# Attention, recurrent layer and two gated feed-forward layers with a final norm

A Trainium2 kernel in Tile, and a series of changes to it. Each change is traced through the code, then its result is given.

Tokens are kept feature-major in three column groups of widths 384, 384 and 288, and `drive` walks a list of steps for an attention phase, an FFN phase, a recurrent phase and a second FFN phase. Weight products are formed on the PE from high and low F32R halves by `mm3`, and the FFNs use a seven-product block scheme twice; the operands of the second use pass through DRAM. Each norm adds eight squares into an `acc` tile; `rms` sums over features with the PE and takes the power on GpSimd, and `spread` broadcasts the result. Large activations live in eighteen named slots handed out by `Slots`, weights in `wslots`, and small tiles rotate in tags such as `xs`, `acc` and `raw`. PE and SP keep the order of the code, and Tile makes the semaphores that order the engines.

## The inputs

The reference program's inputs, by name, type and shape:

~~~text
x_prompt: float32 [1, 1024, 1024]
x_sample: float32 [8, 4, 1024]
cache_k: float32 [1, 8, 128, 4, 64]
cache_v: float32 [1, 8, 128, 4, 64]
state_conv: float32 [1, 8, 3, 1024]
state_h: float32 [1, 8, 1024]
attn_norm: float32 [1, 1024]
w_qkv: float32 [1, 1024, 1536]
w_attn_out: float32 [1, 1024, 1024]
attn_sinks: float32 [1, 16]
rec_norm: float32 [1, 1024]
w_rec_in: float32 [1, 1024, 2048]
conv_w: float32 [1, 4, 1024]
conv_b: float32 [1, 1024]
w_rgate: float32 [1, 4, 256, 256]
b_rgate: float32 [1, 1024]
w_igate: float32 [1, 4, 256, 256]
b_igate: float32 [1, 1024]
lru_lambda: float32 [1, 1024]
w_rec_out: float32 [1, 1024, 1024]
ffn_norm: float32 [2, 1024]
w_ffn_in: float32 [2, 1024, 5632]
w_ffn_out: float32 [2, 2816, 1024]
final_norm: float32 [1024]
~~~

## The kernel

This version passes the check below. Parts that the changes do not touch are left out, as marked.

~~~python
from contextlib import ExitStack
import concourse.bass as bass
import concourse.tile as tile
from concourse import mybir
F32 = mybir.dt.float32
F32R = mybir.dt.float32r
AF = mybir.ActivationFunctionType
OP = mybir.AluOpType
PSUM = bass.MemoryType.PSUM
P = 128
D = 1024
KB = D // P
FF = 2816
NF = FF // P
HD = 64
NH = 16
NKV = 4
SEQ = 1024
NB = SEQ // P
DB, DS = 8, 4
NS = DB * DS
EPS = 1e-6
BIG = -1e33
OFF = [0, 384, 768]
WID = [384, 384, 288]
NT = 3
NV = 6
VW = 192
NRAW = 2
NSLOT = 18
MAN = {mybir.EngineType.PE, mybir.EngineType.SP}
WMAX = 384
WARM = 20
NP0 = 1
PRI = 60
NSH = 4
POOLED = [(), (3, 7), (2, 5)]
SQUARES = [["vggggggg", "vvvvvvvv"], ["vggggggg", "vvvvgggv", "vggggvvv"]]
VEC = {}
_o = 0
for _n, _w in (("attn_norm", 8), ("ffn0", 8), ("rec_norm", 8), ("ffn1", 8), ("final", 8),
               ("cw0", 8), ("cw1", 8), ("cw2", 8), ("cw3", 8), ("cb", 8), ("brg", 8), ("big", 8),
               ("lam", 8), ("sc", 192), ("sh", 64)):
    VEC[_n] = _o
    _o += _w
NVEC = _o
GAP = None
QSC, DIST, SSINK = 0, 8, 264
NCONST = 264
class Slots:
    def __init__(self, names):
        self.free = list(names)
    def get(self):
        return self.free.pop(0)
    def put(self, s):
        self.free.append(s)
class Weight:
    def __init__(self, src, ext=False):
        self.src, self.ext, self.t, self.slot, self.raw = src, ext, None, None, None
    def prep(self, k, early=False):
        nc = k.nc
        ok = [s for s in k.wslots.free if self.ext or s[0] is k.gw]
        if not ok:
            return False
        self.slot = ok[0]
        k.wslots.free.remove(self.slot)
        raw = self.raw = k.gw.tile([P, 1024], F32, name=k.nm("raw"), tag="raw", bufs=NRAW)
        nc.sync.dma_start(raw, self.src)
        self.t = self.slot[0].tile([P, 2, 1024], F32R, name=k.nm("w"), tag=self.slot[1])
        nc.scalar.activation(self.t[:, 0, :], raw, AF.Copy)
        if early:
            k.early.append((self.t, raw))
        else:
            nc.vector.tensor_tensor(self.t[:, 1, :], raw, self.t[:, 0, :].bitcast(F32), OP.subtract)
        return True
    def free(self, k):
        k.wslots.put(self.slot)
class Sums:
    def __init__(self, pair):
        self.pair, self.t, self.slots = pair, None, None
    def prep(self, k):
        nc = k.nc
        if len(k.wslots.free) < 2:
            return False
        self.slots = [k.wslots.get(), k.wslots.get()]
        tt = nc.vector.tensor_tensor
        g, u = (w.raw for w in self.pair)
        c, d = self.t = [s[0].tile([P, 2, 1024], F32R, name=k.nm("w"), tag=s[1]) for s in self.slots]
        lo, hi = slice(0, 512), slice(512, 1024)
        tt(u[:, hi], u[:, lo], u[:, hi], OP.add)
        tt(u[:, lo], g[:, lo], u[:, lo], OP.subtract)
        nc.scalar.activation(c[:, 0, :], u, AF.Copy)
        tt(g[:, lo], u[:, hi], g[:, lo], OP.subtract)
        tt(g[:, hi], g[:, hi], g[:, lo], OP.subtract)
        nc.scalar.activation(d[:, 0, :], g, AF.Copy)
        tt(c[:, 1, :], u, c[:, 0, :].bitcast(F32), OP.subtract)
        tt(d[:, 1, :], g, d[:, 0, :].bitcast(F32), OP.subtract)
        return True
    def free(self, k):
        for s in self.slots:
            k.wslots.put(s)
class Part:
    def __init__(self):
        self.t, self.slot = None, None
    def fill(self, k, raw):
        nc, pin = k.nc, k.tc.keep_in_program_order if k.pinned else lambda x: x
        self.slot = k.wslots.get()
        self.t = self.slot[0].tile([P, 2, 1024], F32R, name=k.nm("w"), tag=self.slot[1])
        pin(nc.scalar.activation(self.t[:, 0, :], raw, AF.Copy))
        pin(nc.vector.tensor_tensor(self.t[:, 1, :], raw, self.t[:, 0, :].bitcast(F32), OP.subtract))
    def free(self, k):
        k.wslots.put(self.slot)
class Mixed:
    def __init__(self, src):
        self.src, self.w, self.s = src, Part(), Part()
    def load(self, k):
        self.raw = k.gw.tile([P, 1024], F32, name=k.nm("raw"), tag="raw", bufs=NRAW)
        k.nc.sync.dma_start(self.raw, self.src)
    def parts(self, k):
        self.w.fill(k, self.raw)
        a, b, c, d = (self.raw[:, i * 256:(i + 1) * 256] for i in range(4))
# ... lines 122 to 125 left out
        tt(b, b, a, OP.subtract)
    def sums(self, k):
        self.s.fill(k, self.raw)
class Whole:
    def __init__(self, src):
        self.src, self.w = src, Part()
    load = Mixed.load
    def parts(self, k):
        self.w.fill(k, self.raw)
    def sums(self, k):
        pass
class Gate:
    def __init__(self):
        self.t, self.open = None, False
    def prep(self, k):
        return self.open
class Operand:
    def __init__(self, src, W, slots):
        self.src, self.W, self.slots, self.t, self.slot = src, W, slots, None, None
    def prep(self, k):
        ok = [x for x in self.slots if x[1].free]
        if not ok:
            return False
        self.pool, self.home = ok[0]
        self.slot = self.home.get()
        t = self.pool().tile([P, 2, 2, WMAX], F32, name=k.nm("o"), tag=self.slot)
        k.nc.sync.dma_start(t[:, :, :, :self.W], self.src())
        self.t = t.bitcast(F32R)
        return True
    def free(self, k):
        self.home.put(self.slot)
class Item:
    def __init__(self, fn, needs=(), frees=None, order=None, mid=()):
        self.fn, self.needs, self.mid = fn, list(needs), mid
        self.order = self.needs if order is None else list(order)
        self.frees = self.needs if frees is None else list(frees)
        self.halves = [self]
# ... lines 163 to 190 left out
class Kern:
    def __init__(self, tc, I, O):
        self.tc, self.nc, self.I, self.O = tc, tc.nc, I, O
        self.uid = 0
    def nm(self, s):
        self.uid += 1
        return f"{s}_{self.uid}"
    def act_tile(self, shape, dt, name):
        s = self.slots.get()
        return self.gp.tile(shape, dt, name=self.nm(name), tag=s), s
    def freeall(self, xs):
        for x in xs:
            self.slots.put(x[1])
    def bank(self, kind="mm"):
        return self.psp.tile([P, 512], F32, name=self.nm(kind), tag=kind, bufs=self.psb[kind])
    def tmp(self, shape, tag, dt=F32, bufs=2):
        return self.tp.tile(shape, dt, name=self.nm(tag), tag=tag, bufs=bufs)
    def prep_next(self, early=True):
        assert self.todo.pop(0).prep(self, early)
    def early_lows(self):
        for i in range(2):
            w, raw = self.early[i]
            for h in range(2):
                c = slice(h * 512, h * 512 + 512)
                self.nc.gpsimd.tensor_tensor(w[:, 1, c], raw[:, c], w[:, 0, c].bitcast(F32), OP.subtract)
    def drive(self, items):
# ... lines 217 to 221 left out
        for it in items:
# ... lines 223 to 226 left out
            else:
# ... lines 228 to 236 left out
                if post:
                    post()
    def mm3(self, out, wh, wl, xh, xl, first, last, more=False):
        mm = lambda *a, **k: self.nc.tensor.matmul(*a, skip_group_check=more, **k)
        mm(out, wh, xh, start=first, stop=False)
        mm(out, wh, xl, start=False, stop=False)
        mm(out, wl, xh, start=False, stop=last)
    def proj(self, w, xs, W):
        ps = self.bank()
        for kb in range(KB):
            self.proj_part(ps, w, xs, W, kb)
        return ps
    def proj_item(self, w, xs, W, fin):
        box = []
        def part(t, h):
            if h == 0:
                box.append(self.bank())
            for kb in range(4 * h, 4 * h + 4):
                self.proj_part(box[0], t, xs(), W, kb)
            if h:
                return fin(box.pop())
        it = Item(lambda t: part(t, 0) or part(t, 1), [w])
        it.halves = [Item(lambda t: part(t, 0), [w], []), Item(lambda t: part(t, 1), [w])]
        return it
    def proj_part(self, ps, w, xs, W, kb):
        x = xs[kb // 2][0]
        c = kb % 2
        self.mm3(ps[:, :W], w[:, 0, kb * P:(kb + 1) * P], w[:, 1, kb * P:(kb + 1) * P],
                 x[:, c, 0, :W], x[:, c, 1, :W], kb == 0, kb == KB - 1)
    def xview(self, t, kb):
        return self.xt[t][kb // 4][0][:, kb % 4, :WID[t]]
    def split(self, hi, lo, src, scale=None):
        nc = self.nc
        if scale is None:
            nc.scalar.activation(hi, src, AF.Copy)
            nc.vector.tensor_tensor(lo, src, hi.bitcast(F32), OP.subtract)
        else:
            nc.scalar.activation(hi, src, AF.Copy, scale=scale)
            nc.vector.scalar_tensor_tensor(lo, src, scale, hi.bitcast(F32), op0=OP.mult, op1=OP.subtract)
    def square(self, t, kb, to="v"):
        nc = self.nc
        W = WID[t]
        if t not in self.acc:
            self.acc[t] = self.gt.tile([P, WMAX], F32, name=self.nm("acc"), tag="acc", bufs=2)
            if W < WMAX:
                nc.gpsimd.memset(self.acc[t][:, W:WMAX], 0.0)
            nc.scalar.activation(self.acc[t][:, :W], self.xview(t, kb), AF.Square)
        else:
            if self.ring:
                sq = self.ring[0]
                self.ring = self.ring[1:] + [sq]
            else:
                sq = self.gt.tile([P, WMAX], F32, name=self.nm("sq"), tag="xs", bufs=2)
            nc.scalar.activation(sq[:, :W], self.xview(t, kb), AF.Square)
            e = nc.gpsimd if to == "g" else nc.vector
            e.tensor_tensor(self.acc[t][:, :W], self.acc[t][:, :W], sq[:, :W], OP.add)
    def rms(self, t):
        nc = self.nc
        mm = nc.tensor.matmul
        ps = self.bank()
        for b in range(3):
            mm(ps[:, WMAX + b:WMAX + b + 1], self.acc[t][:, b * P:(b + 1) * P], self.ones[:, 0:1], start=True, stop=True)
        del self.acc[t]
        col = self.gt.tile([P, 2, 3], F32, name=self.nm("rc"), tag="rc", bufs=2)
        with self.tc.high_priority(PRI):
            nc.vector.tensor_scalar(col[:, 0, :], ps[:, WMAX:WMAX + 3], 1.0 / D, EPS, op0=OP.mult, op1=OP.add)
            nc.gpsimd.tensor_tensor(col[:, 1, :], col[:, 0, :], self.mhalf, OP.pow)
        self.col[t] = col
    def spread(self, t, direct):
        nc = self.nc
        W = WID[t]
        mm = nc.tensor.matmul
        ps = self.bank()
        for b in range(3):
            o, n = b * P, min(P, W - b * P)
            mm(ps[:, o:o + n], self.col[t][:, 1, b:b + 1].to_broadcast([P, P]), self.ident[:, :n], start=True, stop=True)
        self.rp[t] = ps
        if direct:
            self.rs[t] = ps
            return
        rs = self.gt.tile([P, WMAX], F32, name=self.nm("rs"), tag="rs", bufs=2)
        nc.scalar.activation(rs[:, :W], ps[:, :W], AF.Copy)
        self.rs[t] = rs
    def gcol(self, name, kb):
        return self.vec[:, VEC[name] + kb:VEC[name] + kb + 1]
    def norm_steps(self, t, gname, drop=False, direct=False):
        nc = self.nc
        W = WID[t]
        aside = gname[:3] == "ffn"
        def start():
            if aside:
                for i in range(2):
                    nc.sync.dma_start(self.xd[t][:, 4 * i:4 * i + 4, :], self.xt[t][i][0][:, :, :W])
            self.rms(t)
        def apply(kb):
            if kb == 0:
                self.xn[t] = []
            if kb % 2 == 0:
                self.xn[t].append(self.act_tile([P, 2, 2, WMAX], F32R, "xn"))
            o = self.xn[t][-1][0]
            x = self.xview(t, kb)
            y = x if aside else self.gt.tile([P, WMAX], F32, name=self.nm("xs"), tag="xs", bufs=2)[:, :W]
            nc.vector.scalar_tensor_tensor(y, x, self.gcol(gname, kb), self.rs[t][:, :W], op0=OP.mult, op1=OP.mult)
            self.split(o[:, kb % 2, 0, :W], o[:, kb % 2, 1, :W], y)
            if (drop or aside and t == 2) and kb % 4 == 3:
                self.freeall([self.xt[t][kb // 4]])
        return [GAP, start, GAP, lambda: self.spread(t, direct)] + [lambda kb=kb: apply(kb) for kb in range(KB)]
# ... lines 344 to 350 left out
    def lead_square(self, kb):
        self.square(0, kb)
        if kb % 4 == 3:
            self.freeall([self.xt[0][kb // 4]])
    def load_x(self, t):
        self.xt[t] = [self.act_tile([P, 4, WMAX], F32, "x") for _ in range(2)]
        for kb in range(0, KB, 2):
            self.x_piece(t, kb, 2)
    def x_piece(self, t, kb, n):
        self.nc.sync.dma_start(self.xt[t][kb // 4][0][:, kb % 4:kb % 4 + n, :WID[t]], self.I[f"x{t}"][:, kb:kb + n, :])
    def first_norm(self, t):
        return [lambda: self.load_x(t)] + [lambda kb=kb: self.square(t, kb) for kb in range(KB)] + \
            self.norm_steps(t, "attn_norm", drop=True)
    def qkv_items(self, t):
        nc = self.nc
        W = WID[t]
        PW = 384 if t < 2 else 256
        nblk = PW // P
        def scaled(ps, g=1.0):
            y = self.gt.tile([P, WMAX], F32, name=self.nm("xs"), tag="xs", bufs=2)
            nc.vector.scalar_tensor_tensor(y[:, :W], ps[:, :W], g, self.rs[t][:, :W], op0=OP.mult, op1=OP.mult)
            return y
        def k_pair(w0, w1):
            pss = [self.bank(), self.bank()]
            for kb in range(KB):
                for ps, w in zip(pss, (w0, w1)):
                    self.proj_part(ps, w, self.xn[t], W, kb)
            self.kposts = [k_post(ps, p) for p, ps in enumerate(pss)]
# ... lines 379 to 388 left out
        def v_item(w0, w1, b):
# ... lines 390 to 409 left out
            def post():
                if b < nblk:
                    i = OFF[t] // P + b
                    src = ps
                    if t == 0:
                        src = self.gt.tile([P, WMAX], F32, name=self.nm("xs"), tag="xs", bufs=2)
# ... lines 416 to 453 left out
    def att_rounds(self, t):
# ... lines 455 to 458 left out
        def scores(u):
# ... lines 460 to 464 left out
            N = nk * P
# ... lines 466 to 480 left out
        def soft(u):
            with tc.high_priority(PRI):
                soft_(u)
        def soft_(u):
            jobs, nk, i, p, hp = st[u]
            N = nk * P
# ... lines 487 to 501 left out
        def scale(u):
            with tc.high_priority(PRI):
                scale_(u)
        def scale_(u):
            s, sm, nk, i = st[u]
            N = nk * P
# ... lines 508 to 559 left out
    def sample_rounds(self, rounds, first):
        nc, tc = self.nc, self.tc
        mm = nc.tensor.matmul
        SK = 2 * P + 8
        st = {}
        self.vs8 = {}
        def load(bp):
            kv, a = self.act_tile([P, 2 * SK + 512], F32, "skv")
            kt = kv[:, :2 * SK].rearrange("p (a b) -> p a b", a=2)
# ... lines 569 to 588 left out
        def scale(bp):
            s, sm, vv, a = st[bp]
            nc.vector.tensor_tensor(sm[:, 3:4], sm[:, 3:4], sm[:, 2:3], OP.add)
            nc.vector.reciprocal(sm[:, 4:5], sm[:, 3:4])
            nc.vector.tensor_scalar(s, s, sm[:, 4:5], None, op0=OP.mult)
# ... lines 594 to 626 left out
    def sample_finish(self):
        for pr in range(4):
            a = self.att[2][pr][0]
            src = self.as32[:, pr // 2, 2 * (pr % 2):2 * (pr % 2) + 2].rearrange("p h b t -> p h (b t)")
            self.split(a[:, :, 0, 256:288], a[:, :, 1, 256:288], src)
    def out_item(self, w, t, m, src, last=KB - 1):
        return self.out_fin(self.proj(w, src[t], WID[t]), t, m, src, last)
    def out_fin(self, ps, t, m, src, last=KB - 1):
        W = WID[t]
        if m == last:
            self.freeall([y for y in src[t] if y[1] is not None])
        def post():
            x = self.xview(t, m)
            with self.tc.high_priority(PRI):
                self.nc.vector.tensor_tensor(x, ps[:, :W], x, OP.add)
            self.square(t, m)
        return post
    def attn_phase(self):
        nc, tc = self.nc, self.tc
        st = ExitStack()
        def enter():
            pool = lambda n, **k: st.enter_context(tc.tile_pool(name=n, bufs=1, **k))
            kv = pool("kv")
            self.tp = pool("tA")
            self.psp = pool("psA", space=PSUM)
            self.psb = {"s": 2, "pt": 2, "mm": 4}
            self.kT = [kv.tile([P, 2, SEQ], F32R, name=f"kT{p}") for p in range(2)]
            self.V = kv.tile([P, NV, 2, 2 * VW], F32R, name="V")
            nc.gpsimd.memset(self.V.rearrange("p n k (a b) -> p (n k a) b", a=2)[:, :, 64:128].bitcast(F32), 0.0)
            self.k32 = kv.tile([P, 2, P + NS], F32, name="k32")
            self.v32 = kv.tile([P, 256], F32, name="v32")
            self.vs32 = kv.tile([NS, 256], F32, name="vs32")
            self.sbias = kv.tile([P, 2 * P + 8], F32, name="sbias")
            self.qs = kv.tile([P, 2, 4, 4, 8], F32, name="qs")
            self.as32 = kv.tile([P, 2, 4, 4, 8], F32, name="as32")
            self.cst = kv.tile([P, NCONST], F32, name="cst")
            self.sink = kv.tile([P, NH], F32, name="sink")
            self.ssink = kv.tile([P, 1], F32, name="ssink")
        def caches(b):
            nc.sync.dma_start(self.O["nkc"][b], self.I["ck"][b, DS:P, :])
            nc.sync.dma_start(self.O["nvs"][b, 0:P - DS, :], self.I["cvn"][b, DS:P, :])
        def out(t):
            items = [self.proj_item(Weight(self.I["wo"][m]), lambda: self.att[t], WID[t],
                                    lambda ps, m=m: self.out_fin(ps, t, m, self.att)) for m in range(KB)]
            return [lambda: self.load_x(t)] + items
        def head():
            nc.sync.dma_start(self.ident, self.I["ident"])
            nc.sync.dma_start(self.vec[:, KB:], self.I["vec"][:, KB:])
        def warm():
            one = self.tmp([P, 1], "one", bufs=1)
            nc.scalar.activation(one, self.ones[:, 0:1], AF.Square)
            ps = self.bank("s")
            for i in range(WARM):
                nc.tensor.matmul(ps[:, 0:P], self.ones, self.ones, start=True, stop=True)
        def consts():
            nc.sync.dma_start(self.sbias, self.I["sbias"])
            nc.sync.dma_start(self.cst, self.I["cst"])
            nc.sync.dma_start(self.sink, self.I["sink"].partition_broadcast(P))
            nc.sync.dma_start(self.ssink, self.I["ssink"])
        def lead():
            self.xt[0] = [self.act_tile([P, 4, WMAX], F32, "x") for _ in range(2)]
            nc.sync.dma_start(self.vec[:, :KB], self.I["vec"][:, :KB])
        f1 = self.first_norm(1)
        piece = [lambda kb=kb: self.x_piece(0, kb, 1) for kb in range(KB)]
        L = [enter, lead, warm, self.prep_next] + piece[:NP0] + [self.prep_next] + piece[NP0:]
        L += [lambda kb=kb: self.lead_norm(kb) for kb in range(KB)] + [self.early_lows]
        L += [lambda: self.prep_next(False), head] + [lambda kb=kb: self.lead_square(kb) for kb in range(KB)]
        L += merge(self.qkv_items(0), [consts] + f1)
        L += weave(merge(self.qkv_items(1), self.first_norm(2)), self.att_rounds(0))
        L += weave(out(0) + self.qkv_items(2), self.att_rounds(1))
        L += weave(merge(out(1), self.norm_steps(0, "ffn0")), self.sample_rounds(self.att_rounds(2), 3))
        L += [self.sample_finish]
        L += merge(out(2), self.norm_steps(1, "ffn0"))
        self.caches = caches
        return L, st.close
    def ffn_phase(self, l, before, after):
        nc, tc = self.nc, self.tc
        I = self.I
        st = ExitStack()
        hs = Slots([f"h{i}" for i in range(6)])
        T, HD_, OD = {}, {}, {}
        n0, n1 = after
        pools = [(lambda: self.hp, hs), (lambda: self.gp, self.slots)]
        NCH = (NF - 2) // 4
        KEEP = ("b11", "b21", "b22", "t1", "t2", "t3", "t4")
        NPL = 2
        tt = nc.vector.tensor_tensor
        def enter():
            pool = lambda n, **k: st.enter_context(tc.tile_pool(name=f"{n}{l}", bufs=1, **k))
# ... lines 716 to 719 left out
            for t in range(NT):
                HD_[t] = dp.tile([P, 2, 2, WID[t]], F32, name=self.nm("hd"), tag=f"hd{t}")
            for c in range(NCH):
                for i in KEEP:
                    OD[c, i] = dp.tile([P, 2, 2, WMAX], F32, name=self.nm("od"), tag=f"od{c}{i}")
                for i in range(2):
                    OD[c, i] = dp.tile([P, 2, 2, WID[2]], F32, name=self.nm("od"), tag=f"od{c}{i}")
            if l == 0:
                self.psp = self.late.enter_context(tc.tile_pool(name="ps", bufs=1, space=PSUM))
                self.psb = {"mm": 8}
            for i in range(3):
                self.wslots.put((wp, f"x{i}"))
        def leave():
            self.wslots.free = [s for s in self.wslots.free if s[0] is self.gw]
            st.close()
        def small(name):
            return self.tmp([P, WMAX], name, bufs=1)
        def place(f):
            return (f - NPL) // 4, (f - NPL) % 4 // 2, f % 2
        def keep(dst, src):
            W = src.shape[-1]
            T["n"] = T.get("n", 0) + 1
            if T.get("room"):
                hi = T["room"].pop(0)
            elif T["n"] % 2:
                hi = self.tmp([P, WMAX], "hi", bufs=1)
            else:
                hi = self.gt.tile([P, WMAX], F32, name=self.nm("hi"), tag="xs", bufs=2)
            hi = hi[:, :W]
            nc.scalar.activation(hi.bitcast(F32R), src, AF.Copy)
            tt(src.bitcast(F32R), src, hi, OP.subtract)
            nc.sync.dma_start(dst[:, 0, :], hi)
            nc.sync.dma_start(dst[:, 1, :], src)
        def keep_pair(f, h0, h1):
            c, j, half = place(f)
            g = lambda tag: self.gt.tile([P, WMAX], F32, name=self.nm("t"), tag=tag, bufs=2)
            od = lambda i: OD[c, i][:, j]
            if half == 0:
                st1 = T["even"] = (g("acc"), h1)
                tt(st1[0], h1, h0, OP.subtract)
                keep(od("b11"), h0)
                return
            t1, b12 = T.pop("even")
            t2, t4 = g("rs"), g("acc")
            tt(t2, h1, t1, OP.subtract)
            tt(b12, h1, b12, OP.subtract)
            tt(t4, h0, t2, OP.subtract)
            for i, x in zip(KEEP[1:], (h0, h1, t1, t2, b12, t4)):
                keep(od(i), x)
        def h_in(wg, wu, f, t, mid=(), last=False):
            W = WID[t]
# ... lines 771 to 774 left out
            if last:
                self.freeall(self.xn[t])
            def post():
                sg = self.tmp([P, WMAX], "sg")
                nc.scalar.activation(sg[:, :W], g[:, :W], AF.Silu)
                tt(sg[:, :W], u[:, :W], sg[:, :W], OP.mult)
# ... lines 781 to 783 left out
        def put(i, j, y):
            if j == 0:
                T[i] = []
            if j % 2 == 0:
                if i == 4:
                    T[i].append((self.act_tile([P, 2, 2, WMAX], F32R, "T"), self.slots))
                else:
                    s = hs.get()
                    T[i].append(((self.hp.tile([P, 2, 2, WMAX], F32R, name=self.nm("T"), tag=s), s), hs))
            o = T[i][-1][0][0]
            self.split(o[:, j % 2, 0, :], o[:, j % 2, 1, :], y)
        def sums(j):
            y11, y12, y21, y22 = (self.xview(t, kb) for t, kb in ((0, j), (1, j), (0, j + 4), (1, j + 4)))
            tt(y11, y12, y11, OP.subtract)
            put(1, j, y11)
            tt(y12, y22, y12, OP.subtract)
            put(3, j, y12)
            tt(y22, y22, y11, OP.subtract)
            put(2, j, y22)
            tt(y21, y21, y22, OP.subtract)
            put(4, j, y21)
            if j == 3:
                self.freeall(self.xt[0] + self.xt[1])
        def ring():
            T["ring"] = [self.act_tile([P, 4, WMAX], F32, "sq")]
            self.ring = [T["ring"][0][0][:, k] for k in range(4)]
        def unring():
            self.ring = []
            self.freeall(T["ring"])
        def room():
            xs = [self.act_tile([P, 4, WMAX], F32, "hi") for _ in range(2)]
            T["room"] = [x[0][:, k] for x in xs for k in range(4)]
            self.freeall(xs)
        def reload(i):
            T.pop("room", 0)
            for t in range(NT):
                if i == 0:
                    self.xt[t] = []
                self.xt[t].append(self.act_tile([P, 4, WMAX], F32, "x"))
                nc.sync.dma_start(self.xt[t][i][0][:, :, :WID[t]], self.xd[t][:, 4 * i:4 * i + 4, :])
        def seven(wg, wu, ws, f):
            wc, wd = ws
            B11, B21, B22 = self.xn[0][:2], self.xn[0][2:], self.xn[1][2:]
            Tx = {i: [x[0] for x in T[i]] for i in (1, 2, 3, 4)}
            def prod(ps, w, half, xs, first):
                for j in range(4):
                    x = xs[j // 2][0][:, j % 2]
                    c = slice(half * 512 + j * P, half * 512 + (j + 1) * P)
                    self.mm3(ps[:, :WMAX], w[:, 0, c], w[:, 1, c], x[:, 0, :], x[:, 1, :], first and j == 0, j == 3, not first)
            A, B, Dk = self.bank(), self.bank(), self.bank()
            p7, u2 = small(f"e{2 * (f % 2)}"), small(f"e{2 * (f % 2) + 1}")
            sg = self.tmp([P, WMAX], "sg")
            prod(A, wg, 0, B11, True)
            nc.scalar.activation(sg, A[:, :WMAX], AF.Copy)
            prod(Dk, wc, 0, Tx[3], True)
            nc.scalar.activation(p7, Dk[:, :WMAX], AF.Copy)
            prod(A, wd, 0, Tx[2], False)
            nc.scalar.activation(u2, A[:, :WMAX], AF.Copy)
            prod(B, wg, 1, B21, True)
            tt(sg, B[:, :WMAX], sg, OP.add)
            nc.scalar.activation(sg, sg, AF.Silu)
            prod(A, wc, 1, Tx[1], False)
            tt(p7, A[:, :WMAX], p7, OP.add)
            prod(Dk, wu, 1, Tx[4], False)
            tt(u2, Dk[:, :WMAX], u2, OP.add)
            prod(A, wd, 1, B22, False)
            if f == NF - 1:
                self.freeall(self.xn[0] + self.xn[1][2:])
                for i in (1, 2, 3, 4):
                    for x, s in T[i]:
                        s.put(x[1])
            def post():
                g1 = self.gt.tile([P, WMAX], F32, name=self.nm("xs"), tag="xs", bufs=2)
# ... lines 857 to 861 left out
        def add(t, m, ps):
            x = self.xview(t, m)
            tc.keep_in_program_order(tt(x, ps[:, :WID[t]], x, OP.add))
        def h_out(w0, w1, h, t, steps):
            W = WID[t]
            ws = (w0, w1)
            for m in range(KB):
                ps = self.bank()
                for c in range(2):
                    self.mm3(ps[:, :W], ws[c][:, 0, m * P:(m + 1) * P], ws[c][:, 1, m * P:(m + 1) * P],
                             h[:, c, 0, :W], h[:, c, 1, :W], c == 0, c == 1)
                x = self.xview(t, m)
                with tc.high_priority(PRI):
                    tt(x, ps[:, :W], x, OP.add)
                if l == 1 or t < 2:
                    with tc.high_priority(PRI if t == 2 else 0):
                        self.square(t, m, SQUARES[l][t][m])
                for fn in steps.get(m, ()):
                    fn()
        def plain(w, hh, m):
            W = WID[2]
            ps = self.bank()
            for j in range(2):
                for half in range(2):
                    c = slice((m % 2 * 2 + half) * 256 + j * P, (m % 2 * 2 + half) * 256 + (j + 1) * P)
                    self.mm3(ps[:, :W], w[:, 0, c], w[:, 1, c], hh[j][:, half, 0, :W], hh[j][:, half, 1, :W],
                             j + half == 0, j + half == 2)
            add(2, m, ps)
        def unit(w, ws, o, mp, steps):
            b11, t3, b21, t2, h0, h1, t4, t1, b22 = o
            m0, m1 = 2 * mp, 2 * mp + 1
            def prod(ps, w, q, x, first):
                for j in range(2):
                    c = slice(q * 256 + j * P, q * 256 + (j + 1) * P)
                    self.mm3(ps[:, :WMAX], w[:, 0, c], w[:, 1, c], x[:, j, 0, :], x[:, j, 1, :],
                             first and j == 0, j == 1, not first)
            A, B, Dk = self.bank(), self.bank(), self.bank()
            prod(A, w, 0, b11, True)
            add(0, m0, A)
            prod(Dk, ws, 2, t3, True)
            add(1, m1, Dk)
            prod(B, w, 1, b21, True)
            add(0, m0, B)
            steps[0]()
            prod(A, ws, 0, t2, False)
            add(0, m1, A)
            steps[1]()
            plain(w, (h0, h1), m0)
            prod(Dk, w, 3, t4, False)
            add(0, m1, Dk)
            prod(A, ws, 3, t1, False)
            add(1, m1, A)
            plain(w, (h0, h1), m1)
            prod(A, ws, 1, b22, False)
            add(1, m0, A)
        def pair(f):
            return [Weight(I[f"wg{l}"][f], True), Weight(I[f"wu{l}"][f], True)]
        def ins(f, mid=((), (), ())):
            w = pair(f)
            return [Item(lambda a, b, t=t: h_in(a, b, f, t, mid[t]), w, w if t == 2 else []) for t in range(NT)]
        def blocks(f):
            w = pair(f)
            s = Sums(w)
            return [Item(lambda a, b, c: seven(a, b, c, f), w + [s], [s]),
                    Item(lambda a, b: h_in(a, b, f, 2, last=f == NF - 1), w, w)]
        def second():
            O = [[Operand(lambda c=c, i=i: OD[c, i], WMAX if isinstance(i, str) else WID[2], pools)
                  for i in ("b11", "t3", "b21", "t2", 0, 1, "t4", "t1", "b22")] for c in range(NCH)]
            M = [Mixed(I[f"wz{l}"][c, mp]) for c in range(NCH) for mp in range(4)]
            n = len(M)
            M += [Whole(I[f"wd{l}"][k]) for k in range(2)]
            H = [Operand(lambda t=t: HD_[t], WID[t], pools) for t in range(NT)]
            gate = Gate()
            def do(u, what):
                if u < len(M):
                    getattr(M[u], what)(self)
            def fetch(c, i, j):
                for o in O[c][i:j]:
                    assert o.prep(self)
            def pin(on):
                self.pinned = on
            lead = [[lambda: reload(0), lambda: fetch(0, 0, 3)], [lambda: do(0, "load")],
                    [lambda: do(0, "parts"), lambda: do(0, "sums"), lambda: do(1, "load")],
                    [lambda: fetch(0, 3, 9), lambda: do(2, "load"), room],
                    [lambda: reload(1), lambda: do(1, "parts")],
                    [lambda: pin(True)], [lambda: pin(False), ring]]
            items = []
            for u in range(n):
                c, mp = divmod(u, 4)
                def s0(u=u, c=c, mp=mp):
                    if u == 0:
                        do(u + 1, "sums")
                        do(u + 3, "load")
                    if mp < 3 and c + 1 < NCH:
                        fetch(c + 1, 3 * mp, 3 * mp + 3)
                    if mp < 3 and c + 1 == NCH:
                        assert H[mp].prep(self)
                    if u:
                        do(u + 1, "sums")
                        do(u + 3, "load")
                    gate.open = u == n - 1
                st = (s0, lambda u=u: do(u + 2, "parts"))
                p = [M[u].w, M[u].s]
                items.append(Item(lambda a, b, *y, mp=mp, st=st: unit(a, b, y, mp, st), p + O[c],
                                  p + (O[c] if mp == 3 else []), [gate]))
            w = [x.w for x in M[n:]]
            steps = [{}, {2: n0[1:2], 5: n0[3:4]}, {2: n1[1:2], 5: n1[3:4]} if l else {3: n1[1:2], 6: n1[3:4]}]
            last = [Item(lambda a, b, h, t=t: h_out(a, b, h, t, steps[t]), w + [H[t]],
                         (w if t == 2 else []) + [H[t]], [gate]) for t in range(NT)]
            return lead, items, last
        L = [enter]
        a = ins(0, (before[1], (), ()))
        b = ins(1, (before[3], (), ()))
        s = [lambda j=j: sums(j) for j in range(4)]
        L += before[0] + [a[0]] + before[2] + [b[0]] + before[4] + s[:2] + [a[1]] + s[2:] + [b[1]]
        L += [lambda: self.freeall(self.xn[1][:2]), a[2], b[2]]
        lead, units, p = second()
        for f in range(NPL, NF - 2):
            L += blocks(f)
        y, z = blocks(NF - 2), blocks(NF - 1)
        z[0].mid = lead[3]
        L += lead[0] + [y[0]] + lead[1] + [y[1]] + lead[2] + [z[0]] + lead[4] + [z[1]] + lead[5]
        for i, x in enumerate(units):
            if l == 0 and 2 <= i < DB + 2:
                L.append(lambda b=i - 2: self.caches(b))
            L.append(x)
        L += lead[6] + p[:2] + n0[4:] + [p[2]] + n1[4:]
        if l == 0:
            L += [unring]
            L += [lambda m=m: self.square(2, m) for m in range(KB)]
        return L, leave
    def rec_phase(self):
        nc, tc = self.nc, self.tc
        st = ExitStack()
        V_ = self.vec
        col = self.gcol
        Y, S = {0: [], 1: [], 2: []}, {}
        def enter():
            pool = lambda n, **k: st.enter_context(tc.tile_pool(name=n, bufs=1, **k))
            self.yp = pool("yR")
            self.tp = pool("tR")
            self.carry = self.yp.tile([P, KB, 3], F32, name="carry")
            self.hlast = self.yp.tile([P, KB], F32, name="hlast")
            self.ocv = self.yp.tile([P, KB, 9, 3], F32, name="ocv")
            self.ohs = self.yp.tile([P, KB, 9], F32, name="ohs")
            nc.vector.memset(self.carry, 0.0)
            nc.vector.memset(self.hlast, 0.0)
        def width(t):
            return WID[t], 384 if t < 2 else 256
        def par(t, n):
            return n % 2 if t == 2 else t
        def bt(ap):
            return ap.rearrange("p (b j) -> p b j", j=DS)
        def xb_item(w, t, m):
            W, PW = width(t)
# ... lines 1017 to 1044 left out
        def gb_item(w, t, m):
            W, PW = width(t)
# ... lines 1047 to 1049 left out
            def post():
                g = self.tmp([P, WMAX], f"gl{par(t, m // 2)}{m % 2}", bufs=1)
                nc.scalar.activation(g[:, :W], ps[:, :W], AF.Gelu_apprx_tanh)
                S[t, m // 2]["gl", m % 2] = g
            return post
        def gates(wg, t, n):
            W, PW = width(t)
# ... lines 1057 to 1074 left out
        def decay(t, n):
            W, PW = width(t)
# ... lines 1077 to 1089 left out
        def roots(ts, n):
            for t in ts:
                for c in range(2):
                    r = S[t, n][0, c][:, :WID[t]]
                    nc.scalar.activation(r, r, AF.Sqrt)
        def scan(t, n):
            W, PW = width(t)
            u = S.pop((t, n))
            if t == 1:
                Y[t].append((self.yp.tile([P, 2, 2, WMAX], F32R, name=self.nm("y"), tag=f"y{n}"), None))
# ... lines 1100 to 1122 left out
        def shared(key, i, ts, fn):
            w = [Weight(self.I[key][i])]
            return [Item(lambda a, t=t: fn(a, t, i), w, w if t == ts[-1] else []) for t in ts]
        def out(ts, m):
            return shared("wro", m, ts, lambda w, t, m: self.out_item(w, t, m, Y, (NSH - 1) % KB if t == 2 else KB - 1))
        def zipped(main, steps):
            steps = steps + [[]] * (len(main) - len(steps))
            return [x for i, it in enumerate(main) for x in [it] + steps[i]]
# ... lines 1131 to 1157 left out
        def states():
            nc.sync.dma_start(self.O["oconv"], self.ocv)
            nc.sync.dma_start(self.O["oh"], self.ohs)
# ... lines 1161 to 1165 left out
    def softplus_cols(self, cp):
        nc = self.nc
        lam = self.vec[:, VEC["lam"]:VEC["lam"] + 8]
        T = [cp.tile([P, 8], F32, name=f"sp{i}") for i in range(4)]
# ... lines 1170 to 1184 left out
        self.cc = cp.tile([P, 8], F32, name="cc")
        self.nc_ = cp.tile([P, 8], F32, name="ncc")
        ts_(self.cc, T[3], -8.0, None, op0=OP.mult)
        ts_(self.nc_, T[3], 8.0, None, op0=OP.mult)
    def final_steps(self, t):
        nc = self.nc
        W = WID[t]
        def apply(kb):
            x = self.xview(t, kb)
            if kb in POOLED[t]:
                nc.gpsimd.tensor_tensor(x, x, self.rs[t][:, :W], OP.mult)
            else:
                nc.vector.scalar_tensor_tensor(x, x, self.gcol("final", kb), self.rp[t][:, :W], op0=OP.mult, op1=OP.mult)
            step = 1 if t == 2 else 2
            if (kb + 1) % step == 0:
                k0 = kb + 1 - step
                (nc.scalar if t == 2 and kb % 2 else nc.sync).dma_start(self.O[f"y{t}"][:, k0:kb + 1, :], self.xt[t][kb // 4][0][:, k0 % 4:kb % 4 + 1, :W])
        def head():
            self.rms(t)
            for kb in POOLED[t]:
                x = self.xview(t, kb)
                nc.scalar.activation(x, x, AF.Copy, scale=self.gcol("final", kb))
        return [GAP, head, GAP, lambda: self.spread(t, False)] + [lambda kb=kb: apply(kb) for kb in range(KB)]
    def run(self):
        nc, tc = self.nc, self.tc
        with tc.tile_pool(name="const", bufs=1) as cp, tc.tile_pool(name="g", bufs=1) as self.gp, \
                tc.tile_pool(name="gw", bufs=1) as self.gw, tc.tile_pool(name="gt", bufs=1) as self.gt, \
                tc.manual_schedule(engines=MAN), ExitStack() as self.late:
            dp = self.late.enter_context(tc.tile_pool(name="xd", bufs=1, space=bass.MemoryType.DRAM))
            self.xd = [dp.tile([P, KB, WID[t]], F32, name=f"xd{t}") for t in range(NT)]
            self.slots = Slots([f"a{i}" for i in range(NSLOT)])
            self.wslots = Slots([(self.gw, f"w{i}") for i in range(3)])
            self.early = []
            self.pinned = False
            self.ring = []
            self.xt, self.xn, self.acc, self.rs, self.q, self.att, self.hl, self.rp, self.col = {}, {}, {}, {}, {}, {}, {}, {}, {}
            self.ones = cp.tile([P, P], F32, name="ones")
            self.vec = cp.tile([P, NVEC], F32, name="vec")
            self.mhalf = cp.tile([P, 3], F32, name="mhalf")
            nc.vector.memset(self.mhalf, -0.5)
            nc.vector.memset(self.ones, 1.0)
            self.ident = cp.tile([P, P], F32, name="ident")
            n2, n1, n3 = self.norm_steps(2, "ffn0"), self.norm_steps(1, "ffn1"), self.norm_steps(2, "ffn1")
            A, endA = self.attn_phase()
            F0, endF0 = self.ffn_phase(0, [[], n2[1:2], n2[3:], [], []],
                                       [self.norm_steps(0, "rec_norm"), self.norm_steps(1, "rec_norm")])
            R, endR = self.rec_phase()
            F1, endF1 = self.ffn_phase(1, [n1[1:2], n1[3:], [], n3[1:2], n3[3:]],
                                       [self.final_steps(0), self.final_steps(1)])
            self.drive(A + [endA] + F0 + [endF0, lambda: self.softplus_cols(cp)] + R + [endR] + F1 +
                       self.final_steps(2) + [endF1])
def _blocks(w):
    k, n = w.shape
    return w.reshape(k // 128, 128, n // 128, 128).transpose(2, 1, 0, 3).reshape(n // 128, 128, k)
def kernel(**inputs):
# ... lines 1240 to 1242 left out
    A = {k: np.asarray(v) for k, v in inputs.items()}
# ... lines 1244 to 1272 left out
    def cols(v):
        return v.reshape(KB, P).T
# ... lines 1275 to 1311 left out
    I = {k: nc.dram_tensor(f"in_{k}", v.shape, mybir.dt.from_np(v.dtype), kind="ExternalInput").ap() for k, v in arr.items()}
    O = {k: nc.dram_tensor(f"out_{k}", s, F32, kind="ExternalOutput").ap() for k, s in outs.items()}
# ... lines 1314 to 1316 left out
    R = {k: np.asarray(r[f"out_{k}"]) for k in outs}
# ... lines 1318 to 1326 left out
~~~

## The check

Each version is built for the chip and then run in the instruction-level simulator with its race detector on. The run must end, and the outputs must be finite and agree with the reference within bounds. A version can fail by a data race (a PSUM bank conflict among them), a semaphore race, a deadlock, NaN or inf, wrong values, a read of memory that it has not written, or a refusal by the build. The simulator fills memory that was never written with NaN and refuses most reads of bytes that still belong to an earlier tile. Tile gives a tile its slot at its first write; tiles of one tag take their slots in the order in which the code first writes them, while other ready work may be reordered; a deadlock over slots is found when the kernel is built.

## Change 1, to the kernel above

~~~diff
--- before.py
+++ after.py
@@ -35,7 +35,7 @@
 PRI = 60
 NSH = 4
 POOLED = [(), (3, 7), (2, 5)]
-SQUARES = [["vggggggg", "vvvvvvvv"], ["vggggggg", "vvvvgggv", "vggggvvv"]]
+SQUARES = [["vggggggg", "vvvvvvvv"], ["vggggggg", "vvvvgggv", "vggggvvp"]]
 VEC = {}
 _o = 0
 for _n, _w in (("attn_norm", 8), ("ffn0", 8), ("rec_norm", 8), ("ffn1", 8), ("final", 8),
@@ -287,6 +287,12 @@
                 self.ring = self.ring[1:] + [sq]
             else:
                 sq = self.gt.tile([P, WMAX], F32, name=self.nm("sq"), tag="xs", bufs=2)
+            if to == "p":
+                if W < WMAX:
+                    nc.gpsimd.memset(sq[:, W:WMAX], 0.0)
+                nc.scalar.activation(sq[:, :W], self.xview(t, kb), AF.Square)
+                self.more[t] = sq
+                return
             nc.scalar.activation(sq[:, :W], self.xview(t, kb), AF.Square)
             e = nc.gpsimd if to == "g" else nc.vector
             e.tensor_tensor(self.acc[t][:, :W], self.acc[t][:, :W], sq[:, :W], OP.add)
@@ -295,7 +301,13 @@
         mm = nc.tensor.matmul
         ps = self.bank()
         for b in range(3):
-            mm(ps[:, WMAX + b:WMAX + b + 1], self.acc[t][:, b * P:(b + 1) * P], self.ones[:, 0:1], start=True, stop=True)
+            mm(ps[:, WMAX + b:WMAX + b + 1], self.acc[t][:, b * P:(b + 1) * P], self.ones[:, 0:1], start=True,
+               stop=t not in self.more, skip_group_check=t in self.more)
+        if t in self.more:
+            sq = self.more.pop(t)
+            for b in range(3):
+                mm(ps[:, WMAX + b:WMAX + b + 1], sq[:, b * P:(b + 1) * P], self.ones[:, 0:1], start=False, stop=True,
+                   skip_group_check=True)
         del self.acc[t]
         col = self.gt.tile([P, 2, 3], F32, name=self.nm("rc"), tag="rc", bufs=2)
         with self.tc.high_priority(PRI):
@@ -739,12 +751,8 @@
         def keep(dst, src):
             W = src.shape[-1]
             T["n"] = T.get("n", 0) + 1
-            if T.get("room"):
-                hi = T["room"].pop(0)
-            elif T["n"] % 2:
-                hi = self.tmp([P, WMAX], "hi", bufs=1)
-            else:
-                hi = self.gt.tile([P, WMAX], F32, name=self.nm("hi"), tag="xs", bufs=2)
+            hi = self.tmp([P, WMAX], "hi", bufs=1) if T["n"] % 2 else \
+                self.gt.tile([P, WMAX], F32, name=self.nm("hi"), tag="xs", bufs=2)
             hi = hi[:, :W]
             nc.scalar.activation(hi.bitcast(F32R), src, AF.Copy)
             tt(src.bitcast(F32R), src, hi, OP.subtract)
@@ -810,12 +818,7 @@
         def unring():
             self.ring = []
             self.freeall(T["ring"])
-        def room():
-            xs = [self.act_tile([P, 4, WMAX], F32, "hi") for _ in range(2)]
-            T["room"] = [x[0][:, k] for x in xs for k in range(4)]
-            self.freeall(xs)
         def reload(i):
-            T.pop("room", 0)
             for t in range(NT):
                 if i == 0:
                     self.xt[t] = []
@@ -942,23 +945,18 @@
                 self.pinned = on
             lead = [[lambda: reload(0), lambda: fetch(0, 0, 3)], [lambda: do(0, "load")],
                     [lambda: do(0, "parts"), lambda: do(0, "sums"), lambda: do(1, "load")],
-                    [lambda: fetch(0, 3, 9), lambda: do(2, "load"), room],
-                    [lambda: reload(1), lambda: do(1, "parts")],
+                    [lambda: fetch(0, 3, 9), lambda: reload(1)], [lambda: do(1, "parts"), lambda: do(2, "load")],
                     [lambda: pin(True)], [lambda: pin(False), ring]]
             items = []
             for u in range(n):
                 c, mp = divmod(u, 4)
                 def s0(u=u, c=c, mp=mp):
-                    if u == 0:
-                        do(u + 1, "sums")
-                        do(u + 3, "load")
                     if mp < 3 and c + 1 < NCH:
                         fetch(c + 1, 3 * mp, 3 * mp + 3)
                     if mp < 3 and c + 1 == NCH:
                         assert H[mp].prep(self)
-                    if u:
-                        do(u + 1, "sums")
-                        do(u + 3, "load")
+                    do(u + 1, "sums")
+                    do(u + 3, "load")
                     gate.open = u == n - 1
                 st = (s0, lambda u=u: do(u + 2, "parts"))
                 p = [M[u].w, M[u].s]
@@ -982,8 +980,8 @@
         z[0].mid = lead[3]
         L += lead[0] + [y[0]] + lead[1] + [y[1]] + lead[2] + [z[0]] + lead[4] + [z[1]] + lead[5]
         for i, x in enumerate(units):
-            if l == 0 and 2 <= i < DB + 2:
-                L.append(lambda b=i - 2: self.caches(b))
+            if l == 0 and i < DB:
+                L.append(lambda b=i: self.caches(b))
             L.append(x)
         L += lead[6] + p[:2] + n0[4:] + [p[2]] + n1[4:]
         if l == 0:
@@ -1216,7 +1214,7 @@
             self.wslots = Slots([(self.gw, f"w{i}") for i in range(3)])
             self.early = []
             self.pinned = False
-            self.ring = []
+            self.ring, self.more = [], {}
             self.xt, self.xn, self.acc, self.rs, self.q, self.att, self.hl, self.rp, self.col = {}, {}, {}, {}, {}, {}, {}, {}, {}
             self.ones = cp.tile([P, P], F32, name="ones")
             self.vec = cp.tile([P, NVEC], F32, name="vec")
~~~

The last square of column group 2 in the second FFN stays in a `ring` buffer, which `rms` feeds to the PE through `start=False` matmuls; `room` is dropped and reloads, loads and cache copies are reordered. Two things are to be checked: whether the slots taken by `reload(1)` and `do(2, "load")` come free in the new order, and whether each `start=False` matmul adds to the `acc` sum in its `ps` column.

Before `z[0]`, `reload(0)` and `fetch(0, 0, 3)` hold the last six activation slots. `seven` at `NF - 1` gives back eight, and six in `hs`. `fetch(0, 3, 9)` takes the six, `reload(1)` three of the eight. `do(2, "load")` takes the `raw` buffer of `M[0]`, last read by `do(0, "sums")` in `lead[2]`. Both needs are met.

In `rms(2)`, `ps` is `[P, 512]` F32, one 2 KiB bank, and the sums lie in columns 384, 385 and 386 on 128 partitions. The Trainium skill, page "PSUM — Partial Sum Buffer", says that a starting matmul clears the written-bits of the whole bank in its quadrants; one without the flag adds where the bit is set and overwrites where it is clear. The `start=True` matmul for 385 clears the bit of 384, and that for 386 clears 385. Only 386 is still set when the `sq` loop begins.

So `b = 0` and `b = 1` overwrite the `acc` sum with the squares of `kb = 7` alone, 128 of 1024 features. Tokens 768 to 1023 are scaled far too large; the 32 sample columns, in `b = 2`, keep the full sum.

Verdict: it gives wrong values.

Result: the version gave wrong values.

~~~text
output 0 (1, 1024, 1024): relative error 9.149e-01 (under 2e-2 is asked for); farthest at (0, 995, 918): -337.4703674316406 for -118.16712188720703
output 1 (8, 4, 1024): relative error 3.576e-06 (under 2e-2 is asked for); farthest at (4, 3, 30): 9.592275619506836 for 9.592774391174316
output 2 (1, 1, 128, 4, 64): relative error 5.989e-07 (under 2e-2 is asked for); farthest at (0, 0, 60, 0, 53): -7.5776472091674805 for -7.577632427215576
output 3 (1, 1, 128, 4, 64): relative error 6.035e-07 (under 2e-2 is asked for); farthest at (0, 0, 90, 0, 59): -8.526494026184082 for -8.526508331298828
output 4 (1, 8, 128, 4, 64): relative error 1.929e-07 (under 2e-2 is asked for); farthest at (0, 5, 125, 2, 17): -7.968545436859131 for -7.968552589416504
[cut]
~~~

## Change 2, to the kernel above

~~~diff
--- before.py
+++ after.py
@@ -298,10 +298,13 @@
             mm(ps[:, WMAX + b:WMAX + b + 1], self.acc[t][:, b * P:(b + 1) * P], self.ones[:, 0:1], start=True, stop=True)
         del self.acc[t]
         col = self.gt.tile([P, 2, 3], F32, name=self.nm("rc"), tag="rc", bufs=2)
+        hl = self.gt.tile([P, 2, 3], F32R, name=self.nm("rh"), tag="rh", bufs=2)
         with self.tc.high_priority(PRI):
             nc.vector.tensor_scalar(col[:, 0, :], ps[:, WMAX:WMAX + 3], 1.0 / D, EPS, op0=OP.mult, op1=OP.add)
             nc.gpsimd.tensor_tensor(col[:, 1, :], col[:, 0, :], self.mhalf, OP.pow)
-        self.col[t] = col
+            nc.vector.tensor_copy(hl[:, 0, :], col[:, 1, :])
+            nc.vector.tensor_tensor(hl[:, 1, :], col[:, 1, :], hl[:, 0, :].bitcast(F32), OP.subtract)
+        self.hl[t], self.col[t] = hl, col
     def spread(self, t, direct):
         nc = self.nc
         W = WID[t]
@@ -739,12 +742,8 @@
         def keep(dst, src):
             W = src.shape[-1]
             T["n"] = T.get("n", 0) + 1
-            if T.get("room"):
-                hi = T["room"].pop(0)
-            elif T["n"] % 2:
-                hi = self.tmp([P, WMAX], "hi", bufs=1)
-            else:
-                hi = self.gt.tile([P, WMAX], F32, name=self.nm("hi"), tag="xs", bufs=2)
+            hi = self.tmp([P, WMAX], "hi", bufs=1) if T["n"] % 2 else \
+                self.gt.tile([P, WMAX], F32, name=self.nm("hi"), tag="xs", bufs=2)
             hi = hi[:, :W]
             nc.scalar.activation(hi.bitcast(F32R), src, AF.Copy)
             tt(src.bitcast(F32R), src, hi, OP.subtract)
@@ -810,12 +809,7 @@
         def unring():
             self.ring = []
             self.freeall(T["ring"])
-        def room():
-            xs = [self.act_tile([P, 4, WMAX], F32, "hi") for _ in range(2)]
-            T["room"] = [x[0][:, k] for x in xs for k in range(4)]
-            self.freeall(xs)
         def reload(i):
-            T.pop("room", 0)
             for t in range(NT):
                 if i == 0:
                     self.xt[t] = []
@@ -942,23 +936,18 @@
                 self.pinned = on
             lead = [[lambda: reload(0), lambda: fetch(0, 0, 3)], [lambda: do(0, "load")],
                     [lambda: do(0, "parts"), lambda: do(0, "sums"), lambda: do(1, "load")],
-                    [lambda: fetch(0, 3, 9), lambda: do(2, "load"), room],
-                    [lambda: reload(1), lambda: do(1, "parts")],
+                    [lambda: fetch(0, 3, 9), lambda: reload(1)], [lambda: do(1, "parts"), lambda: do(2, "load")],
                     [lambda: pin(True)], [lambda: pin(False), ring]]
             items = []
             for u in range(n):
                 c, mp = divmod(u, 4)
                 def s0(u=u, c=c, mp=mp):
-                    if u == 0:
-                        do(u + 1, "sums")
-                        do(u + 3, "load")
                     if mp < 3 and c + 1 < NCH:
                         fetch(c + 1, 3 * mp, 3 * mp + 3)
                     if mp < 3 and c + 1 == NCH:
                         assert H[mp].prep(self)
-                    if u:
-                        do(u + 1, "sums")
-                        do(u + 3, "load")
+                    do(u + 1, "sums")
+                    do(u + 3, "load")
                     gate.open = u == n - 1
                 st = (s0, lambda u=u: do(u + 2, "parts"))
                 p = [M[u].w, M[u].s]
@@ -982,8 +971,8 @@
         z[0].mid = lead[3]
         L += lead[0] + [y[0]] + lead[1] + [y[1]] + lead[2] + [z[0]] + lead[4] + [z[1]] + lead[5]
         for i, x in enumerate(units):
-            if l == 0 and 2 <= i < DB + 2:
-                L.append(lambda b=i - 2: self.caches(b))
+            if l == 0 and i < DB:
+                L.append(lambda b=i: self.caches(b))
             L.append(x)
         L += lead[6] + p[:2] + n0[4:] + [p[2]] + n1[4:]
         if l == 0:
~~~

`rms` now also splits the `pow` result into a new `hl` tile kept in `self.hl`, while `room` is dropped and the reloads, weight loads and cache copies around the units are reordered. Two things are to be checked: whether every `rh` buffer can be reused although nothing shown outside `rms` reads `hl`, and whether `raw` tiles and activation slots are released before the moved `reload(1)` and `do(2, "load")` need them.

Each `hl` is written by `tensor_copy` in half 0, then read there and written in half 1 by `tensor_tensor`, both on VectorE in one `rms` call. Tile releases a tile after its recorded accesses, and the entry in `self.hl` records none. With `bufs=2`, a third `hl` waits only for these two instructions on the first, which need nothing from later calls.

Of 18 activation slots, `xn[0]`, `xn[1][2:]`, `xn[2]` and `T[4]` hold 4 + 2 + 4 + 2; `reload(0)` and `fetch(0, 0, 3)` take the other six. `seven` at `NF - 1` returns eight, and six in `hs`. The kernel above already makes the six asserted `prep` calls of `fetch(0, 3, 9)` in this `mid`; they take the `hs` slots, and `reload(1)` takes three of the eight.

`raw` has `NRAW = 2`. `do(2, "load")` reuses the buffer of `M[0]`, last read by `do(0, "sums")` in `lead[2]`. In `s0`, `do(u + 1, "sums")` precedes `do(u + 3, "load")`, which reuses that buffer. Without `room`, `keep` ends its use of `hi` in its own call, and `caches` copies between DRAM tensors and holds no tile.

Verdict: it passes the check.

Result: the version passed the check.

## Change 3, on top of change 2

~~~diff
--- before.py
+++ after.py
@@ -34,8 +34,7 @@
 NP0 = 1
 PRI = 60
 NSH = 4
-POOLED = [(), (3, 7), (2, 5)]
-SQUARES = [["vggggggg", "vvvvvvvv"], ["vggggggg", "vvvvgggv", "vggggvvv"]]
+POOLED = [(), (5, 7), (2, 5)]
 VEC = {}
 _o = 0
 for _n, _w in (("attn_norm", 8), ("ffn0", 8), ("rec_norm", 8), ("ffn1", 8), ("final", 8),
@@ -273,7 +272,7 @@
         else:
             nc.scalar.activation(hi, src, AF.Copy, scale=scale)
             nc.vector.scalar_tensor_tensor(lo, src, scale, hi.bitcast(F32), op0=OP.mult, op1=OP.subtract)
-    def square(self, t, kb, to="v"):
+    def square(self, t, kb):
         nc = self.nc
         W = WID[t]
         if t not in self.acc:
@@ -282,14 +281,9 @@
                 nc.gpsimd.memset(self.acc[t][:, W:WMAX], 0.0)
             nc.scalar.activation(self.acc[t][:, :W], self.xview(t, kb), AF.Square)
         else:
-            if self.ring:
-                sq = self.ring[0]
-                self.ring = self.ring[1:] + [sq]
-            else:
-                sq = self.gt.tile([P, WMAX], F32, name=self.nm("sq"), tag="xs", bufs=2)
+            sq = self.gt.tile([P, WMAX], F32, name=self.nm("sq"), tag="xs", bufs=2)
             nc.scalar.activation(sq[:, :W], self.xview(t, kb), AF.Square)
-            e = nc.gpsimd if to == "g" else nc.vector
-            e.tensor_tensor(self.acc[t][:, :W], self.acc[t][:, :W], sq[:, :W], OP.add)
+            nc.vector.tensor_tensor(self.acc[t][:, :W], self.acc[t][:, :W], sq[:, :W], OP.add)
     def rms(self, t):
         nc = self.nc
         mm = nc.tensor.matmul
@@ -309,6 +303,7 @@
         nc = self.nc
         W = WID[t]
         mm = nc.tensor.matmul
+        hl = self.hl[t]
         ps = self.bank()
         for b in range(3):
             o, n = b * P, min(P, W - b * P)
@@ -675,6 +670,7 @@
         def head():
             nc.sync.dma_start(self.ident, self.I["ident"])
             nc.sync.dma_start(self.vec[:, KB:], self.I["vec"][:, KB:])
+            nc.gpsimd.tensor_copy(self.idr, self.ident)
         def warm():
             one = self.tmp([P, 1], "one", bufs=1)
             nc.scalar.activation(one, self.ones[:, 0:1], AF.Square)
@@ -803,12 +799,6 @@
             put(4, j, y21)
             if j == 3:
                 self.freeall(self.xt[0] + self.xt[1])
-        def ring():
-            T["ring"] = [self.act_tile([P, 4, WMAX], F32, "sq")]
-            self.ring = [T["ring"][0][0][:, k] for k in range(4)]
-        def unring():
-            self.ring = []
-            self.freeall(T["ring"])
         def reload(i):
             for t in range(NT):
                 if i == 0:
@@ -869,7 +859,7 @@
                     tt(x, ps[:, :W], x, OP.add)
                 if l == 1 or t < 2:
                     with tc.high_priority(PRI if t == 2 else 0):
-                        self.square(t, m, SQUARES[l][t][m])
+                        self.square(t, m)
                 for fn in steps.get(m, ()):
                     fn()
         def plain(w, hh, m):
@@ -937,7 +927,7 @@
             lead = [[lambda: reload(0), lambda: fetch(0, 0, 3)], [lambda: do(0, "load")],
                     [lambda: do(0, "parts"), lambda: do(0, "sums"), lambda: do(1, "load")],
                     [lambda: fetch(0, 3, 9), lambda: reload(1)], [lambda: do(1, "parts"), lambda: do(2, "load")],
-                    [lambda: pin(True)], [lambda: pin(False), ring]]
+                    [lambda: pin(True)], [lambda: pin(False)]]
             items = []
             for u in range(n):
                 c, mp = divmod(u, 4)
@@ -954,7 +944,7 @@
                 items.append(Item(lambda a, b, *y, mp=mp, st=st: unit(a, b, y, mp, st), p + O[c],
                                   p + (O[c] if mp == 3 else []), [gate]))
             w = [x.w for x in M[n:]]
-            steps = [{}, {2: n0[1:2], 5: n0[3:4]}, {2: n1[1:2], 5: n1[3:4]} if l else {3: n1[1:2], 6: n1[3:4]}]
+            steps = [{}, {2: n0[1:2], 5: n0[3:4]}, {1: n1[1:2], 4: n1[3:4]}]
             last = [Item(lambda a, b, h, t=t: h_out(a, b, h, t, steps[t]), w + [H[t]],
                          (w if t == 2 else []) + [H[t]], [gate]) for t in range(NT)]
             return lead, items, last
@@ -976,7 +966,6 @@
             L.append(x)
         L += lead[6] + p[:2] + n0[4:] + [p[2]] + n1[4:]
         if l == 0:
-            L += [unring]
             L += [lambda m=m: self.square(2, m) for m in range(KB)]
         return L, leave
     def rec_phase(self):
@@ -1205,7 +1194,6 @@
             self.wslots = Slots([(self.gw, f"w{i}") for i in range(3)])
             self.early = []
             self.pinned = False
-            self.ring = []
             self.xt, self.xn, self.acc, self.rs, self.q, self.att, self.hl, self.rp, self.col = {}, {}, {}, {}, {}, {}, {}, {}, {}
             self.ones = cp.tile([P, P], F32, name="ones")
             self.vec = cp.tile([P, NVEC], F32, name="vec")
@@ -1213,6 +1201,7 @@
             nc.vector.memset(self.mhalf, -0.5)
             nc.vector.memset(self.ones, 1.0)
             self.ident = cp.tile([P, P], F32, name="ident")
+            self.idr = cp.tile([P, P], F32R, name="idr")
             n2, n1, n3 = self.norm_steps(2, "ffn0"), self.norm_steps(1, "ffn1"), self.norm_steps(2, "ffn1")
             A, endA = self.attn_phase()
             F0, endF0 = self.ffn_phase(0, [[], n2[1:2], n2[3:], [], []],
~~~

The `ring` tiles and `SQUARES` go, so every square after a norm's first uses an `xs` tile and a VectorE add; `idr` and an `hl` lookup are added, one `POOLED` index changes, and group 1's next norm starts earlier. Two things are to be checked: whether the `xs` and `acc` rotations still drain with `n1` at steps 1 and 4, and whether `self.hl[t]` and `ident` are set before `spread` and the `idr` copy read them.

Each `sq` is written by ScalarE and read by one VectorE add in the same `square` call; `y` in `apply` and `hi` in `keep` are also finished within their calls. All accesses of such an `xs` tile therefore stand before the request two places later. `acc` has `bufs=2`: `rms(0)` reads `acc[0]` at `m = 2` of group 1, and `acc[2]` is first written in group 2 or after it, so that buffer is free for it. `n1[1:2]` calls `rms(1)` at `m = 1` of group 2, when all eight squares of group 1 stand earlier. With `spread(1)` at `m = 4`, three more `bank()` calls out of eight precede `n1[4:]`.

`norm_steps` and `final_steps` put `rms(t)` before `spread(t)`; for group 1 that is step 1 before step 4. `rms` has then stored `self.hl[t]`, and the lookup issues no instruction. In `head`, the DMA into `self.ident` stands before `nc.gpsimd.tensor_copy(self.idr, self.ident)`, so Tile makes the copy wait for it. `POOLED[1]` scales feature blocks 5 and 7 in the final `head` after `rms(1)`, and `apply` tests the same tuple, so each gain is applied once.

Verdict: it passes the check.

Result: the version passed the check.

## Change 4, on top of change 2

~~~diff
--- before.py
+++ after.py
@@ -35,7 +35,7 @@
 PRI = 60
 NSH = 4
 POOLED = [(), (3, 7), (2, 5)]
-SQUARES = [["vggggggg", "vvvvvvvv"], ["vggggggg", "vvvvgggv", "vggggvvv"]]
+SQUARES = [["vggggggg", "vvvvvvvv"], ["vggggggg", "vvvvgggv", "vggggvvp"]]
 VEC = {}
 _o = 0
 for _n, _w in (("attn_norm", 8), ("ffn0", 8), ("rec_norm", 8), ("ffn1", 8), ("final", 8),
@@ -287,6 +287,12 @@
                 self.ring = self.ring[1:] + [sq]
             else:
                 sq = self.gt.tile([P, WMAX], F32, name=self.nm("sq"), tag="xs", bufs=2)
+            if to == "p":
+                if W < WMAX:
+                    nc.gpsimd.memset(sq[:, W:WMAX], 0.0)
+                nc.scalar.activation(sq[:, :W], self.xview(t, kb), AF.Square)
+                self.more[t] = sq
+                return
             nc.scalar.activation(sq[:, :W], self.xview(t, kb), AF.Square)
             e = nc.gpsimd if to == "g" else nc.vector
             e.tensor_tensor(self.acc[t][:, :W], self.acc[t][:, :W], sq[:, :W], OP.add)
@@ -298,13 +304,10 @@
             mm(ps[:, WMAX + b:WMAX + b + 1], self.acc[t][:, b * P:(b + 1) * P], self.ones[:, 0:1], start=True, stop=True)
         del self.acc[t]
         col = self.gt.tile([P, 2, 3], F32, name=self.nm("rc"), tag="rc", bufs=2)
-        hl = self.gt.tile([P, 2, 3], F32R, name=self.nm("rh"), tag="rh", bufs=2)
         with self.tc.high_priority(PRI):
             nc.vector.tensor_scalar(col[:, 0, :], ps[:, WMAX:WMAX + 3], 1.0 / D, EPS, op0=OP.mult, op1=OP.add)
             nc.gpsimd.tensor_tensor(col[:, 1, :], col[:, 0, :], self.mhalf, OP.pow)
-            nc.vector.tensor_copy(hl[:, 0, :], col[:, 1, :])
-            nc.vector.tensor_tensor(hl[:, 1, :], col[:, 1, :], hl[:, 0, :].bitcast(F32), OP.subtract)
-        self.hl[t], self.col[t] = hl, col
+        self.col[t] = col
     def spread(self, t, direct):
         nc = self.nc
         W = WID[t]
@@ -1205,7 +1208,7 @@
             self.wslots = Slots([(self.gw, f"w{i}") for i in range(3)])
             self.early = []
             self.pinned = False
-            self.ring = []
+            self.ring, self.more = [], {}
             self.xt, self.xn, self.acc, self.rs, self.q, self.att, self.hl, self.rp, self.col = {}, {}, {}, {}, {}, {}, {}, {}, {}
             self.ones = cp.tile([P, P], F32, name="ones")
             self.vec = cp.tile([P, NVEC], F32, name="vec")
~~~

The `hl` split is removed from `rms`, and the last square of column group 2 in the second FFN is written to a separate buffer stored in `self.more` instead of being added to `acc`. Two things are to be checked: whether the sum that `rms(2)` forms for the final norm covers all eight squares, and whether no remaining code reads `self.hl`.

In the second FFN, `h_out` calls `self.square(t, m, SQUARES[l][t][m])` for group 2, and the entry for `m = 7` is now `p`. That branch zeroes the columns of `sq` past 288, writes the square of feature block 7, stores that buffer in `self.more[2]` and returns before `e.tensor_tensor`. `acc[2]` therefore holds blocks 0 to 6, which are 896 of 1024 features. The matmuls of `rms` read `self.acc[t]` and `self.ones`, not `self.more`; the diff adds `self.more` and only stores into it.

`rms(2)` still multiplies by `1.0 / D`, with `D = 1024`. If the eight blocks are of equal size, the mean square is 7/8 of its value, and the power of -0.5 comes out larger by the square root of 8/7, about 1.07. `final_steps(2)` applies this factor through both `rs` and `rp`, so tokens 768 to 1023 and the 32 sample rows all come out some 7 percent too large.

Without the split, `rms` stores `self.col[t]` alone, as in the kernel above, whose printed lines only initialise `self.hl`; `spread` reads `col`. The removal is harmless, and the missing block makes the values wrong.

Verdict: it gives wrong values.

Result: the version gave wrong values.

~~~text
output 0 (1, 1024, 1024): relative error 3.539e-02 (under 2e-2 is asked for); farthest at (0, 1018, 918): -126.69347381591797 for -117.3313217163086
output 1 (8, 4, 1024): relative error 6.999e-02 (under 2e-2 is asked for); farthest at (2, 0, 901): -110.63397979736328 for -102.66300201416016
output 2 (1, 1, 128, 4, 64): relative error 5.989e-07 (under 2e-2 is asked for); farthest at (0, 0, 60, 0, 53): -7.5776472091674805 for -7.577632427215576
output 3 (1, 1, 128, 4, 64): relative error 6.035e-07 (under 2e-2 is asked for); farthest at (0, 0, 90, 0, 59): -8.526494026184082 for -8.526508331298828
output 4 (1, 8, 128, 4, 64): relative error 1.929e-07 (under 2e-2 is asked for); farthest at (0, 5, 125, 2, 17): -7.968545436859131 for -7.968552589416504
[cut]
~~~
